# A change to a kernel

A Trainium2 kernel in raw Bass. Each change is traced through the code before it is run; then its result is given, and at the end why.

## The inputs

From the reference program:

~~~python
D_MODEL = 1024
BATCH = 1
SEQ = 256
DEPTH = 1
HEAD_DIM = 64
N_HEADS_MOBA = 8
N_HEADS_RWKV = 8
W_MOBA = N_HEADS_MOBA * HEAD_DIM
W_RWKV = N_HEADS_RWKV * HEAD_DIM
MOBA_BLOCK = 256
MOBA_TOPK = 3
Q_CHUNK = 32
NUM_BUCKETS = 32
MAX_DISTANCE = 1024
D_FF = 2816
DECAY_LORA = 64
AAA_LORA = 64
GATE_LORA = 160
RMS_EPS = 1e-6
GN_EPS = HEAD_DIM * 1e-5
IN_COLS = 3 * W_MOBA + 3 * W_RWKV + 2 * D_MODEL
kernel_name = "hybrid_moba_rwkv7_macaron"
_drawn_inputs = setup_inputs
def setup_inputs(seed: int = 0) -> dict:
    key = jax.random.key(seed)
    ks = iter(jax.random.split(key, 48))
    L, D = DEPTH, D_MODEL
    nrm = lambda shape, s: s * jax.random.normal(next(ks), shape, jnp.float32)
    uni = lambda shape, lo, hi: jax.random.uniform(next(ks), shape, jnp.float32, lo, hi)
    return {
        "x": jax.random.normal(next(ks), (BATCH, SEQ, D), jnp.float32),
        "rel_bias": nrm((NUM_BUCKETS, N_HEADS_MOBA), 0.1),
        "norm_ffn1": 1.0 + nrm((L, D), 0.05),
        "ffn1_gate": _dense(next(ks), (L, D, D_FF), D),
        "ffn1_up": _dense(next(ks), (L, D, D_FF), D),
        "ffn1_down": _dense(next(ks), (L, D_FF, D), D_FF),
        "norm_mix": 1.0 + nrm((L, D), 0.05),
        "w_in": _dense(next(ks), (L, D, IN_COLS), D),
        "mix_rkv": uni((L, 3, W_RWKV), 0.0, 1.0),
        "mix_wag": uni((L, 3, D), 0.0, 1.0),
        "w_lora_a": _dense(next(ks), (L, D, DECAY_LORA), D),
        "w_lora_b": _dense(next(ks), (L, DECAY_LORA, W_RWKV), DECAY_LORA, 0.1),
        "w0": uni((L, W_RWKV), -6.5, -1.5),
        "a_lora_a": _dense(next(ks), (L, D, AAA_LORA), D),
        "a_lora_b": _dense(next(ks), (L, AAA_LORA, W_RWKV), AAA_LORA, 0.1),
        "a0": nrm((L, W_RWKV), 0.1),
        "g_lora_a": _dense(next(ks), (L, D, GATE_LORA), D),
        "g_lora_b": _dense(next(ks), (L, GATE_LORA, W_RWKV), GATE_LORA),
        "k_k": 0.85 + nrm((L, W_RWKV), 0.05),
        "k_a": 1.0 + nrm((L, W_RWKV), 0.05),
        "r_k": nrm((L, N_HEADS_RWKV, HEAD_DIM), 0.1),
        "ln_x_w": 1.0 + nrm((L, W_RWKV), 0.05),
        "ln_x_b": nrm((L, W_RWKV), 0.02),
        "proj_a": _dense(next(ks), (L, W_MOBA, D), W_MOBA),
        "proj_b": _dense(next(ks), (L, W_RWKV, D), W_RWKV),
        "w_out": _dense(next(ks), (L, D, D), D),
        "norm_ffn2": 1.0 + nrm((L, D), 0.05),
        "ffn2_gate": _dense(next(ks), (L, D, D_FF), D),
        "ffn2_up": _dense(next(ks), (L, D, D_FF), D),
        "ffn2_down": _dense(next(ks), (L, D_FF, D), D_FF),
        "norm_final": 1.0 + nrm((D,), 0.05),
    }
def setup_inputs(seed=0):
    import zlib
    import numpy as np
    out = dict(_drawn_inputs(seed))
    spreads = {}
    factors = {'rel_bias': 6.669,
     'w_lora_a': 8.0,
     'w_lora_b': 8.0,
     'a_lora_a': 4.762,
     'a_lora_b': 4.783,
     'a0': 4.563,
     'k_k': 5.559,
     'k_a': 3.994,
     'ln_x_w': 4.118,
     'ln_x_b': 8.0,
     'norm_ffn2': 2.935}
    for name, (base, spread) in spreads.items():
        noise = np.random.default_rng([zlib.crc32(name.encode()), seed]).standard_normal(out[name].shape)
        drawn = base * np.exp(spread * noise) if base else spread * noise
        out[name] = __import__('jax').numpy.asarray(drawn.astype(out[name].dtype))
    for name, factor in factors.items():
        out[name] = (out[name] * factor).astype(out[name].dtype)
    return out
~~~

## The kernel

This version passes the check below. Parts that the changes do not touch are left out, as marked.

~~~python
from contextlib import ExitStack
import concourse.bass as bass
from concourse import mybir
import numpy as np
F32 = mybir.dt.float32
F32R = mybir.dt.float32r
ALU = mybir.AluOpType
ACT = mybir.ActivationFunctionType
P = 128
T = 256
D = 1024
KD = D // P
FF = 2816
FT = FF // P
W = 256
H = 8
HD = 64
WM = H * HD
HT = WM // P
C = 64
NCH = T // C
DL, AL, GL = 64, 64, 160
NB, MAXD = 32, 1024
RMS_EPS = 1e-6
GN_EPS = HD * 1e-5
NEG = -1e30
KS = (7, 7, 8)
NDOWN = len(KS) * D // W
EXP_HALF = float(np.exp(-0.5))
N_FFN1 = 0
N_DOWN1 = N_FFN1 + 2 * FF // W
N_RKV = N_DOWN1 + NDOWN
N_QK = N_RKV + 3 * WM // W
N_V = N_QK + 2 * WM // W
N_GATE = N_V + WM // W
N_PROJ = N_GATE + 2 * D // W
N_OUT = N_PROJ + D // W
N_FFN2 = N_OUT + D // W
N_DOWN2 = N_FFN2 + 2 * FF // W
N_ALL = N_DOWN2 + NDOWN
VECS = {}
# ... lines 42 to 45 left out
NVEC = sum(c for _, c in VECS.values())
CONSTS = ("ident", "flip", "mean_d", "head_sum", "head_mean")
CCOL = {name: i * P for i, name in enumerate(CONSTS)}
CHUNK = ("sui", "low_a", "low_r", "g2", "lev2", "lev4", "lev8", "lev16", "lev32")
KCOL = {name: len(CONSTS) * P + i * C for i, name in enumerate(CHUNK)}
C_SUI, C_EPS = KCOL["sui"], len(CONSTS) * P + len(CHUNK) * C
C_HOT = C_EPS + 2
C_NEG = C_HOT + 384
C_ALL = C_NEG + 384
# ... lines 55 to 79 left out
    c[:H, C_NEG:C_NEG + 384] = np.where(dist < 0, NEG, 0.0)[None, :]
    return c
SIGNALS = """
x_in0 x_in1 vec_in ident_in const_in gain1_in gain1_T gain1_ready vecT x_T x_loaded vec_ready
hi_ready lo_ready multiplied
sq_one sq_sum last_sq mean_sq rms_ready rstd_ready gained hhi_ready hlo_ready h_ready
gate_taken up_taken silu_done hid_prod hid_hi hid_lo down_first x_ffn_even x_ffn_odd
bias_row bias_row_sb bias_out bias_in bias_flip bias_ready
lora_in pads_zero h_diff xw_ready xa_ready xg_ready
mix_taken gate_sigmoid
tw_done ta_done tg_done tw_ready ta_ready tg_ready
z_done a_done g_done sig_w a_ready g_ready decay_ready scan_inputs
dve_chain kk_sq_in kk_sq kk_ss kk_norm kk_inv kk_spread kk_scaled rkk_ready rkk_sum rk_wide rk_spread bonus_done
ab_ready v_ready kc_ready
s_done logits negmax exp_done prob_ready pt_done pt_ready pv_done ya_hi ya_lo
vt_done vt_ready tok_done tok_ready
aa_pair tt_pair kt_pair n_masked n_ready tt_masked tt_eye nr_raw kk_raw nr_ready kk_ready
u_done t_done iu_ready x_done x_ready g_ready2 inv_done inv_ready
x1_done x1_ready as_done as_ready as_ready_act rh_done rh_ready in_done phi_done phi_ready psi_ready y_in
st_done st_ready y_done y_ready gmean gdiff gsq gvar gstd gscale gspread yb_ready yb_hi yb_lo
proj_a pa_hi pa_lo merged m_hi m_lo x_mix
final_T final_copied final_copied_act out_stored
""".split()
def trunk(nc, A, consts, out):
    bias_dram = nc.dram_tensor("bias_rows", (H, 384), F32, kind="Internal").ap()
    with ExitStack() as ctx:
        def sb(name, shape, dt=F32, scope=ctx):
            return scope.enter_context(nc.sbuf_tensor(name, shape, dt))
        sg = {n: ctx.enter_context(nc.semaphore(n)) for n in SIGNALS}
        w_landed = [ctx.enter_context(nc.semaphore(f"w_landed{i}")) for i in range(2)]
        two = [ctx.enter_context(nc.psum_tensor(f"two{i}", [P, 2, 512], F32)) for i in range(4)]
        bank = [two[i // 2][:, i % 2] for i in range(8)]
        raw = [sb(f"w_raw{i}", [P, KD, W]) for i in range(2)]
        whi = [sb(f"w_hi{i}", [P, KD, W], F32R) for i in range(2)]
        wlo = [sb(f"w_lo{i}", [P, KD, W], F32R) for i in range(2)]
# ... lines 115 to 122 left out
        def mat(name):
            return cst[:, CCOL[name]:CCOL[name] + P]
        def inner(name):
            return cst[:, KCOL[name]:KCOL[name] + C].unsqueeze(1).to_broadcast([P, H, C])
        def inner4(name):
            return cst[:, KCOL[name]:KCOL[name] + C].unsqueeze(1).unsqueeze(1).to_broadcast([P, 2, HT, C])
        def joined(t):
            return t.rearrange("p s j t -> p (s j) t")
        def half_banks(i):
            return two[i][:, :, 0:HT * C].rearrange("p s (j t) -> p s j t", t=C)
        def paired(i, kind):
            return two[i][:].rearrange("p s (j a t) -> p a s j t", j=HT, a=2)[:, kind]
        ident, flip = mat("ident"), mat("flip")
        rstd2 = rstd[:, 0:T].unsqueeze(1).to_broadcast([P, 2, T])
        def v(name, i):
            return vec[:, VECS[name][0] + i:VECS[name][0] + i + 1]
        with ExitStack() as sc:
            h_f = sb("h_f", [P, KD, T], scope=sc)
            hhi_f = sb("hhi_f", [P, KD, T], F32R, scope=sc)
            hlo_f = sb("hlo_f", [P, KD, T], F32R, scope=sc)
            silu = sb("silu", [P, 2, T], scope=sc)
            prod = sb("prod", [P, 2, T], scope=sc)
            hid_hi = sb("hid_hi_t", [P, FT, T], F32R, scope=sc)
            hid_lo = sb("hid_lo_t", [P, FT, T], F32R, scope=sc)
            out_tok = sb("out_tok", [P, 2, D], scope=sc)
            x_tok = sb("x_tok", [P, 2, D], scope=sc)
            vec_rows = sb("vec_rows", [NVEC, P], scope=sc)
            rel = sb("rel", [NB, H], scope=sc)
        with ExitStack() as mix:
            def mb(name, shape, dt=F32, scope=mix):
                return sb(name, shape, dt, scope)
# ... lines 154 to 162 left out
            AR = mb("AR", [P, 2, HT, T])
# ... lines 164 to 204 left out
            with ExitStack() as sc:
# ... lines 206 to 208 left out
                NR = mb("NR", [P, 2, 2, 2, HT, C], scope=sc)
                KK = mb("KK", [P, 2, 2, 2, HT, C], scope=sc)
                G = mb("G", [P, 2, 2, HT, C], scope=sc)
                TI = mb("TI", [P, 2, 2, 2, HT, C], scope=sc)
                TT, IU = TI[:, 0], TI[:, 1]
# ... lines 214 to 216 left out
                AX = mb("AX", [P, 2, H, P], scope=sc)
                AS = TI[:].rearrange("p a J s j t -> p (a J s j t)").rearrange("p (J h n) -> p J h n", J=2, n=P)
                gs = mb("gs", [P, 2, 2 * H], scope=sc)
                gx = mb("gx", [P, HT, P], scope=sc)
            with ExitStack() as sc:
                ybhi = mb("ybhi", [P, HT, T], F32R, scope=sc)
                yblo = mb("yblo", [P, HT, T], F32R, scope=sc)
                pa = mb("pa", [P, 2, 2, T], scope=sc)
                mg = mb("mg", [P, KD, T], scope=sc)
                mhi = mb("mhi", [P, KD, T], F32R, scope=sc)
                mlo = mb("mlo", [P, KD, T], F32R, scope=sc)
        h_m1 = h_m[:, :, 1:T + 1]
        NORM_BANKS = ((4, 5), (6, 7))
        FINAL = ((0, 1), (5, 6))
        yy = r
        gate_w = [A["ffn1_gate"][0].rearrange("(c p) f -> p c f", p=P),
                  A["ffn2_gate"][0].rearrange("(c p) f -> p c f", p=P)]
        up_w = [A["ffn1_up"][0].rearrange("(c p) f -> p c f", p=P),
                A["ffn2_up"][0].rearrange("(c p) f -> p c f", p=P)]
        down_w = [A["ffn1_down"][0].rearrange("(c p) f -> p c f", p=P),
# ... lines 237 to 241 left out
        FFN = ((0, N_FFN1, N_DOWN1), (1, N_FFN2, N_DOWN2))
        NG = FF // W
        def vector_rows(engine, name, signal):
            (at, cols), src = VECS[name], A[name]
            flat = {1: "d -> d", 2: "l d -> (l d)", 3: "l a d -> (l a d)"}[len(src.shape)]
            src = (src if len(src.shape) == 1 else src.rearrange(flat)).rearrange("(c p) -> c p", p=P)
            engine.dma_start(vec_rows[at:at + cols, :], src).then_inc(signal, 16)
        block = ctx.enter_context(nc.Block())
        @block.sync
        def _(sp):
            def load(n, half, slot, src, kts=KD, first=0):
                if not isinstance(n, int) or n >= 2:
                    sp.wait_ge(sg["lo_ready"], n - 1)
                sp.dma_start(raw[slot][:, first:first + kts], src).then_inc(w_landed[slot], 16)
            xs = A["x"][0].rearrange("(j p) d -> p j d", p=P)
            sp.dma_start(cst[:, 0:P], consts[:, 0:P]).then_inc(sg["ident_in"], 16)
# ... lines 258 to 305 left out
        def landings(n):
            return n // 2 + 1 + max(0, min(n // 2, N_OUT // 2 - 1) - N_PROJ // 2 + 1)
# ... lines 308 to 344 left out
            def mixed(which, dst, signal):
                for c in range(KD):
                    nc.gpsimd.tensor_scalar(dst[:, c], diff[:, c], v("mix_wag", which * KD + c), None,
                                            ALU.mult).then_inc(signal, 1)
                pool.wait_ge(signal, KD)
                nc.gpsimd.tensor_tensor(dst, dst, h_m[:, :, 1:T + 1], ALU.add).then_inc(signal, 1)
# ... lines 351 to 372 left out
        def _(act):
            def hi(n, half, slot, kts=KD):
                act.wait_ge(w_landed[slot], 16 * half)
                if not isinstance(n, int) or n >= 2:
                    act.wait_ge(sg["multiplied"], n - 1)
                nc.scalar.activation(whi[slot][:, 0:kts], raw[slot][:, 0:kts], ACT.Copy).then_inc(sg["hi_ready"], 1)
            def hi_at(n, kts=KD):
                hi(n, landings(n), n % 2, kts)
            def rms_root(q, cols=slice(0, T + 2)):
                act.wait_ge(sg["mean_sq"], q + 1)
                nc.scalar.activation(rstd[:, cols], bank[4][:, cols], ACT.Sqrt,
                                     bias=cst[:, C_EPS:C_EPS + 1]).then_inc(sg["rms_ready"], 1)
            def h_hi(q, j, src, dst):
                act.wait_ge(sg["gained"], q * KD + 2 * j + 2)
                nc.scalar.activation(dst[:, 2 * j:2 * j + 2], src[:, 2 * j:2 * j + 2],
                                     ACT.Copy).then_inc(sg["hhi_ready"], 1)
            def ffn(f, base, down):
                extra = EXTRA2 if f else 0
                g0 = NG * f
                def body(i, nexts):
                    nexts[0]()
                    act.wait_ge(sg["gate_taken"], i + (g0 + 1))
                    nc.scalar.activation(silu[:], silu[:], ACT.Silu).then_inc(sg["silu_done"], 1)
                    nexts[1]()
                    act.wait_ge(sg["hid_prod"], i + (g0 + 1))
                    nc.scalar.activation(hid_hi[:, bass.ds(i * 2, 2)], prod[:], ACT.Copy).then_inc(sg["hid_hi"], 1)
                def nexts(i):
                    return [lambda s=s: hi(2 * i + (base + 2 + s), i + (base // 2 + 2 + extra), s) for s in range(2)]
                body(0, nexts(0))
                with act.Fori(1, NG - 1) as i:
                    body(i, nexts(i))
                body(NG - 1, [lambda s=s: hi(down + s, down // 2 + 1 + extra, s) for s in range(2)])
                for s in range(NDOWN):
                    if s == NDOWN - 1 and f == 0:
                        h_hi(1, 3, h_m1, hhi_m)
                    if s + 2 < NDOWN:
                        hi(down + s + 2, (down + s + 2) // 2 + 1 + extra, s % 2, KS[(s + 2) % 3])
                    elif f == 0:
                        hi(down + s + 2, (down + s + 2) // 2 + 1, s % 2)
                    if s % 3 == 2 and s < NDOWN - 1 and f == 0:
                        h_hi(1, s // 3, h_m1, hhi_m)
# ... lines 414 to 419 left out
            act.wait_ge(sg["vecT"], 1)
            nc.scalar.activation(vec[:, KD:NVEC], bank[5][:, KD:NVEC], ACT.Copy).then_inc(sg["vec_ready"], 1)
            ffn(0, N_FFN1, N_DOWN1)
            def attend(i):
                if 1 <= i <= H:
# ... lines 425 to 427 left out
                    nc.scalar.activation(pt[:, (i - 1) % 2], bank[2 + (i - 1) % 2][:, 0:3 * P],
                                         ACT.Copy).then_inc(sg["pt_ready"], 1)
                if i < H:
                    act.wait_ge(sg["negmax"], i + 1)
# ... lines 432 to 497 left out
            def norm_square(J):
                ts = slice(J * P, (J + 1) * P)
                act.wait_ge(sg["gdiff"], J + 1)
                nc.scalar.activation(tmp[:, :, ts], yy[:, :, ts], ACT.Square).then_inc(sg["gsq"], 1)
            def norm_root(J):
                act.wait_ge(sg["gvar"], J + 1)
                nc.scalar.activation(gs[:, J, 0:H], bank[NORM_BANKS[J][1]][:, 0:H], ACT.Sqrt,
                                     bias=cst[:, C_EPS + 1:C_EPS + 2]).then_inc(sg["gstd"], 1)
# ... lines 506 to 550 left out
            def hi_half(c, half):
                if half == 0:
                    act.wait_ge(w_landed[c % 2], 16 * landings(N_PROJ + c))
                    act.wait_ge(sg["proj_a"], c - 1)
                else:
                    act.wait_ge(sg["multiplied"], N_PROJ + c - 1)
                ks_ = slice(half * HT, (half + 1) * HT)
                nc.scalar.activation(whi[c % 2][:, ks_], raw[c % 2][:, ks_],
                                     ACT.Copy).then_inc(sg["hi_ready"] if half else sg["pa_hi"], 1)
# ... lines 560 to 577 left out
            ffn(1, N_FFN2, N_DOWN2)
            act.wait_ge(sg["x_ffn_odd"], 1 + KD)
            nc.scalar.activation(prod[:], x[:, KD - 2:KD], ACT.Square).then_inc(sg["last_sq"], 1)
            rms_root(3, slice(T, T + 2))
            act.wait_ge(sg["rstd_ready"], 4)
# ... lines 583 to 587 left out
        def _(dve):
            chain = [0]
            def link(ins):
                chain[0] += 1
                ins.then_inc(sg["dve_chain"], 1)
                dve.wait_ge(sg["dve_chain"], chain[0])
            def lo(n, slot, kts=KD):
                dve.wait_ge(sg["hi_ready"], n + 1)
                nc.vector.tensor_tensor(wlo[slot][:, 0:kts], raw[slot][:, 0:kts],
                                        whi[slot][:, 0:kts].bitcast(F32), ALU.subtract).then_inc(sg["lo_ready"], 1)
            GAINS = ("norm_ffn1", "norm_mix", "norm_ffn2", "norm_final")
            def gain(q, j, dst):
                for m in range(2):
                    nc.vector.tensor_scalar(dst[:, 2 * j + m], x[:, 2 * j + m], v(GAINS[q], 2 * j + m), None,
                                            ALU.mult).then_inc(sg["gained"], 1)
            def h_lo(q, j, src, hh, hl):
                dve.wait_ge(sg["hhi_ready"], 4 * q + j + 1)
                nc.vector.tensor_tensor(hl[:, 2 * j:2 * j + 2], src[:, 2 * j:2 * j + 2],
                                        hh[:, 2 * j:2 * j + 2].bitcast(F32), ALU.subtract).then_inc(sg["hlo_ready"], 1)
            def inverse_rms(q, cols=slice(0, T + 2)):
                dve.wait_ge(sg["rms_ready"], q + 1)
                nc.vector.reciprocal(rstd[:, cols], rstd[:, cols]).then_inc(sg["rstd_ready"], 1)
                dve.wait_ge(sg["rstd_ready"], q + 1)
            def ffn(f, base, down):
                g0 = NG * f
                def body(i, nexts):
                    dve.wait_ge(sg["multiplied"], i * 2 + (base + 1))
                    if not isinstance(i, int) or i + g0 > 0:
                        dve.wait_ge(sg["hid_prod"], i + g0)
                    nc.vector.tensor_tensor(silu[:], bank[0][:].rearrange("p (m t) -> p m t", m=2), rstd2,
                                            ALU.mult).then_inc(sg["gate_taken"], 1)
                    nexts[0]()
                    dve.wait_ge(sg["multiplied"], i * 2 + (base + 2))
                    if not isinstance(i, int) or i + g0 > 0:
                        dve.wait_ge(sg["hid_lo"], i + g0)
                    nc.vector.tensor_tensor(prod[:], bank[1][:].rearrange("p (m t) -> p m t", m=2), rstd2,
                                            ALU.mult).then_inc(sg["up_taken"], 1)
                    dve.wait_ge(sg["up_taken"], i + (g0 + 1))
                    dve.wait_ge(sg["silu_done"], i + (g0 + 1))
                    nc.vector.tensor_tensor(prod[:], silu[:], prod[:], ALU.mult).then_inc(sg["hid_prod"], 1)
                    nexts[1]()
                    dve.wait_ge(sg["hid_hi"], i + (g0 + 1))
                    nc.vector.tensor_tensor(hid_lo[:, bass.ds(i * 2, 2)], prod[:],
                                            hid_hi[:, bass.ds(i * 2, 2)].bitcast(F32),
                                            ALU.subtract).then_inc(sg["hid_lo"], 1)
                def nexts(i):
                    return [lambda s=s: lo(2 * i + (base + 2 + s), s) for s in range(2)]
                body(0, nexts(0))
                with dve.Fori(1, NG - 1) as i:
                    body(i, nexts(i))
                body(NG - 1, [lambda s=s: lo(down + s, s) for s in range(2)])
                q, hv = 2 * f + 1, (h_m1, h_f)[f]
                for s in range(NDOWN):
                    j = s // 3
                    if s == NDOWN - 1 and f == 0:
                        h_lo(q, j, hv, hhi_m, hlo_m)
                    if s + 2 < NDOWN or f == 0:
                        lo(down + s + 2, s % 2, KS[(s + 2) % 3] if s + 2 < NDOWN else KD)
                    if s % 3 == 1:
                        for m in range(2):
                            if m == 0:
                                dve.wait_ge(sg["down_first"], j + f * (D // W) + 1)
                            else:
                                dve.wait_ge(sg["multiplied"], down + 3 * j + 3)
                            nc.vector.scalar_tensor_tensor(out=x[:, 2 * j + m], in0=bank[2 + m][:, 0:T], scalar=0.5,
                                                           in1=x[:, 2 * j + m], op0=ALU.mult, op1=ALU.add)\
                                .then_inc((sg["x_ffn_even"], sg["x_ffn_odd"])[m], 1)
                        for signal in ("x_ffn_even", "x_ffn_odd"):
                            dve.wait_ge(sg[signal], j + f * (D // W) + 2)
                        gain(q, j, hv)
                    if s % 3 == 2 and s < NDOWN - 1 and f == 0:
                        h_lo(q, j, hv, hhi_m, hlo_m)
            nc.vector.memset(idle[:, 0:1], 0.0).then_inc(sg["x_ffn_even"], 1)
            nc.vector.memset(idle[:, 1:2], 0.0).then_inc(sg["x_ffn_odd"], 1)
            for q in range(4):
                dve.wait_ge(sg["x_T"], q + 1)
# ... lines 664 to 677 left out
            nc.vector.tensor_tensor(bias_sb[:], bank[6][0:H, 0:384], cst[0:H, C_NEG:C_NEG + 384],
                                    ALU.add).then_inc(sg["bias_row_sb"], 1)
            dve.wait_ge(sg["vec_ready"], 1)
            ffn(0, N_FFN1, N_DOWN1)
            link(nc.vector.memset(h_m[:, :, 0:1], 0.0))
            inverse_rms(1)
            dve.wait_ge(sg["hlo_ready"], 8)
            nc.vector.tensor_tensor(h_m1, h_m1, rstd[:, 0:T].unsqueeze(1).to_broadcast([P, KD, T]),
                                    ALU.mult).then_inc(sg["h_ready"], 1)
            def take(c):
                dve.wait_ge(sg["multiplied"], N_RKV + c + 1)
                src = bank[c % 2][:].rearrange("p (m t) -> p m t", m=2)
                if c in (10, 11):
# ... lines 691 to 701 left out
            def shift_mix(which, dst, chunk):
                dve.wait_ge(sg["mix_taken"], chunk)
                src = rkv[:, which * HT:(which + 1) * HT]
                link(nc.vector.tensor_tensor(kt[:], src[:, :, 0:T], src[:, :, 1:T + 1], ALU.subtract))
                for j in range(HT):
                    last = nc.vector.scalar_tensor_tensor(out=dst[:, j], in0=kt[:, j], scalar=v("mix_rkv", which * HT + j),
                                                          in1=src[:, j, 1:T + 1], op0=ALU.mult, op1=ALU.add)
                link(last)
# ... lines 710 to 840 left out
            def norm_centre(J):
                ts = slice(J * P, (J + 1) * P)
                dve.wait_ge(sg["gmean"], J + 1)
                nc.vector.tensor_tensor(yy[:, :, ts], yy[:, :, ts],
                                        bank[NORM_BANKS[J][0]][:].rearrange("p (j t) -> p j t", j=HT),
                                        ALU.subtract).then_inc(sg["gdiff"], 1)
            def norm_scale(J):
                dve.wait_ge(sg["gstd"], J + 1)
                link(nc.vector.reciprocal(gs[:, J, H:2 * H], gs[:, J, 0:H]))
                nc.vector.tensor_copy(gx[:].rearrange("p j (a n) -> p (j a) n", a=2),
                                      gs[:, J, H:2 * H].unsqueeze(2).to_broadcast([P, H, HD])).then_inc(sg["gscale"], 1)
            def norm_apply(J):
                ts = slice(J * P, (J + 1) * P)
                dve.wait_ge(sg["gspread"], J + 1)
                link(nc.vector.tensor_tensor(yy[:, :, ts], yy[:, :, ts],
                                             bank[NORM_BANKS[J][0]][:].rearrange("p (j t) -> p j t", j=HT), ALU.mult))
                dve.wait_ge(sg["bonus_done"], 3)
                for j in range(HT):
                    last = nc.vector.scalar_tensor_tensor(out=yy[:, j, ts], in0=yy[:, j, ts], scalar=v("ln_x_w", j),
                                                          in1=k[:, j, ts], op0=ALU.mult, op1=ALU.add)
                link(last)
                dve.wait_ge(sg["g_ready"], 2)
                nc.vector.tensor_tensor(kt[:, :, ts], yy[:, :, ts], gg[:, :, ts], ALU.mult).then_inc(sg["yb_ready"], 1)
# ... lines 864 to 897 left out
            def state_step(q):
                dve.wait_ge(sg["psi_ready"], 2)
                dve.wait_ge(sg["st_done"], q)
                for b in range(2):
                    bs = slice(64 * b, 64 * b + 64)
                    nc.vector.tensor_tensor(state[bs, q - 1], psi[bs, q % 2, q // 2],
                                            bank[b][bs, 0:HT * C].rearrange("p (j n) -> p j n", n=C),
                                            ALU.add).then_inc(sg["st_ready"], 1)
            def y_state(q, where):
                dve.wait_ge(sg["y_in"], 2)
                dve.wait_ge(sg["y_done"], q)
                for b in range(2):
                    bs = slice(64 * b, 64 * b + 64)
                    ys = yy[bs, :, q * C:(q + 1) * C]
                    nc.vector.tensor_tensor(ys, two[where][bs, b, 0:HT * C].rearrange("p (j t) -> p j t", t=C), ys,
                                            ALU.add).then_inc(sg["y_ready"], 1)
# ... lines 914 to 931 left out
            def gated_a(c):
                dve.wait_ge(sg["proj_a"], c + 1)
                link(nc.vector.tensor_tensor(pa[:, c % 2], gates[:, 2 * c:2 * c + 2], bank2(2 * (c % 2)), ALU.mult))
            def lo_half(c, half):
                if half == 0:
                    dve.wait_ge(sg["pa_hi"], c - 1)
                else:
                    dve.wait_ge(sg["hi_ready"], N_PROJ + c + 1)
                ks_ = slice(half * HT, (half + 1) * HT)
                nc.vector.tensor_tensor(wlo[c % 2][:, ks_], raw[c % 2][:, ks_], whi[c % 2][:, ks_].bitcast(F32),
                                        ALU.subtract).then_inc(sg["lo_ready"] if half else sg["pa_lo"], 1)
            gated_a(0)
            gated_a(1)
            lo_half(2, 0)
            lo_half(3, 0)
            for c in range(4):
                if c >= 2:
                    gated_a(c)
                dve.wait_ge(sg["multiplied"], N_PROJ + c + 1)
                link(nc.vector.tensor_tensor(mg[:, 2 * c:2 * c + 2], gates[:, KD + 2 * c:KD + 2 * c + 2],
                                             bank2(2 * (c % 2) + 1), ALU.mult))
                nc.vector.tensor_tensor(mg[:, 2 * c:2 * c + 2], mg[:, 2 * c:2 * c + 2], pa[:, c % 2],
                                        ALU.add).then_inc(sg["merged"], 1)
                if c < 2:
                    lo_half(c + 2, 1)
                if c == 2:
                    lo(N_PROJ + c + 2, c % 2)
                dve.wait_ge(sg["m_hi"], c + 1)
                nc.vector.tensor_tensor(mlo[:, 2 * c:2 * c + 2], mg[:, 2 * c:2 * c + 2],
                                        mhi[:, 2 * c:2 * c + 2].bitcast(F32), ALU.subtract).then_inc(sg["m_lo"], 1)
                if c == 3:
                    lo(N_PROJ + c + 2, c % 2)
            for c in range(4):
                dve.wait_ge(sg["multiplied"], N_OUT + c + 1)
                nc.vector.tensor_tensor(x[:, 2 * c:2 * c + 2], x[:, 2 * c:2 * c + 2], bank2(4 + c % 2),
                                        ALU.add).then_inc(sg["x_mix"], 1)
                dve.wait_ge(sg["x_mix"], c + 1)
                gain(2, c, h_f)
                if c == 3:
                    h_lo(2, c, h_f, hhi_f, hlo_f)
                lo(N_OUT + c + 2, c % 2)
# ... lines 973 to 982 left out
        def _(pe):
            mm = nc.tensor.matmul
            def part(dst, lhsT, rhs, start=False):
                return mm(dst, lhsT, rhs, start=start, stop=True, skip_group_check=True)
            def three(dst, slot, k_, cols, xh, xl, start, stop):
                mm(dst, whi[slot][:, k_, cols], xl, start=start, stop=False)
                mm(dst, wlo[slot][:, k_, cols], xh, start=False, stop=False)
                return mm(dst, whi[slot][:, k_, cols], xh, start=False, stop=stop)
            def mean_square(q, cols=True):
                pe.wait_ge(sg["sq_sum"], 4 * q + (4 if cols else 3))
                if cols:
                    for a in range(2):
                        part(bank[4][:, 0:T], mat("mean_d"), sqsum[:, a], a == 0)
                sums = [sqsum[:, 0], sqsum[:, 1]]
                if not cols:
                    pe.wait_ge(sg["last_sq"], 1)
                    sums += [prod[:, 0], prod[:, 1]]
                for j in range(2):
                    for a, total in enumerate(sums):
                        last = part(bank[4][:, T + j:T + j + 1], total[:, j * P:(j + 1) * P],
                                    mat("mean_d")[:, 0:1], not cols and a + j == 0)
                last.then_inc(sg["mean_sq"], 1)
            def columns(dst, slot, hh, hl, q=None, ks=range(KD)):
                for m in range(2):
                    if q is not None and m == 1:
                        mean_square(q)
                    for c in ks:
                        if q is not None and m == 0 and c % 2 == 0:
                            pe.wait_ge(sg["hlo_ready"], 4 * q + c // 2 + 1)
                        last = three(dst[:, m * T:(m + 1) * T], slot, c, slice(m * P, (m + 1) * P),
                                     hh[:, c], hl[:, c], c == ks[0], c == ks[-1])
                return last
            def ffn(f, base, down, q):
                g0 = NG * f
                def chunk(i, s, q_=None):
                    pe.wait_ge(sg["lo_ready"], 2 * i + (base + 1 + s))
                    if not isinstance(i, int) or i + g0 > 0:
                        pe.wait_ge((sg["gate_taken"], sg["up_taken"])[s], i + g0)
                    columns(bank[s], s, hhi_f, hlo_f, q_).then_inc(sg["multiplied"], 1)
                chunk(0, 0, q)
                if f == 0:
                    pe.wait_ge(sg["vec_in"], 16 * len(VECS))
                    nc.tensor.transpose(bank[5][:, 0:NVEC], vec_rows[:], ident[0:NVEC, 0:NVEC]).then_inc(sg["vecT"], 1)
                    mm(bank[6][0:H, 0:384], rel[:], cst[0:NB, C_HOT:C_HOT + 384], start=True, stop=True)\
                        .then_inc(sg["bias_row"], 1)
                chunk(0, 1)
                with pe.Fori(1, NG) as i:
                    chunk(i, 0)
                    chunk(i, 1)
                with pe.Fori(0, D // W // 2) as jp:
                    for t in range(6):
                        part_, s, half = t % 3, t % 2, t // 3
                        k0 = sum(KS[:part_])
                        pe.wait_ge(sg["lo_ready"], 6 * jp + (down + t + 1))
                        pe.wait_ge(sg["hid_lo"], g0 + (k0 + KS[part_] + 1) // 2)
                        for m in range(2):
                            if part_ == 0:
                                pe.wait_ge((sg["x_ffn_even"], sg["x_ffn_odd"])[m], 2 * jp + (f * (D // W) + half + 1))
                            for c in range(KS[part_]):
                                last = three(bank[2 + m][:, 0:T], s, c, slice(m * P, (m + 1) * P),
                                             hid_hi[:, k0 + c], hid_lo[:, k0 + c],
                                             k0 + c == 0, k0 + c == FT - 1)
                            if part_ == 2 and m == 0:
                                last.then_inc(sg["down_first"], 1)
                        last.then_inc(sg["multiplied"], 1)
            pe.wait_ge(sg["ident_in"], 16)
            for q in range(4):
                pe.wait_ge(sg[f"x_in{q // 2}"], 16)
# ... lines 1051 to 1060 left out
            def product(c, s, q=None):
                pe.wait_ge(sg["lo_ready"], N_RKV + c + 1)
                if not isinstance(c, int) or c >= 2:
                    pe.wait_ge(sg["mix_taken"], c - 1)
                columns(bank[s], s, hhi_m, hlo_m, q).then_inc(sg["multiplied"], 1)
            product(0, 0, 1)
            product(1, 1)
# ... lines 1068 to 1070 left out
            def lora_in(dst, w, xs, rows):
                for c in range(KD):
                    last = mm(dst, w[:, c, rows], xs[:, c], start=c == 0, stop=c == KD - 1)
                return last
# ... lines 1075 to 1094 left out
            def head_sums(dst, src):
                for J in range(2):
                    for j in range(HT):
                        last = part(dst[:, J * H + 2 * j:J * H + 2 * j + 2], src[:, j, J * P:(J + 1) * P],
                                    mat("head_sum")[:, 0:P:HD], J + j == 0)
                return last
            def spread(b, src):
                flat = src[:].rearrange("p j t -> p (j t)")
                for J in range(2):
                    for j in range(HT):
                        last = nc.tensor.transpose(bank[b + j // 2][:, (j % 2) * T + J * P:(j % 2) * T + (J + 1) * P],
                                                   flat[:, J * WM + j * P:J * WM + (j + 1) * P], ident)
                return last
# ... lines 1108 to 1193 left out
            def norm_mean(J):
                pe.wait_ge(sg["y_ready"], 4 * J + 2)
                mm(bank[NORM_BANKS[J][0]][:], mat("head_mean"), yy[:, :, J * P:(J + 1) * P], start=True,
                   stop=True).then_inc(sg["gmean"], 1)
            def norm_var(J):
                pe.wait_ge(sg["gsq"], J + 1)
                for j in range(HT):
                    last = part(bank[NORM_BANKS[J][1]][:, 2 * j:2 * j + 2], tmp[:, j, J * P:(J + 1) * P],
                                mat("head_mean")[:, 0:P:HD], j == 0)
                last.then_inc(sg["gvar"], 1)
            def norm_spread(J):
                pe.wait_ge(sg["gscale"], J + 1)
                for j in range(HT):
                    last = nc.tensor.transpose(bank[NORM_BANKS[J][0]][:, j * P:(j + 1) * P], gx[:, j], ident)
                last.then_inc(sg["gspread"], 1)
# ... lines 1209 to 1212 left out
            def halves(i):
                return slice(64 * i, 64 * i + 64)
            def slots(J):
                for j in range(HT):
                    for par in range(2):
                        for c in range(2):
                            cols = slice((2 * J + c) * C, (2 * J + c + 1) * C)
                            yield j, par, c, cols
            def pair(J, i, lhs, out_cols):
                for j, par, c, cols in slots(J):
                    last = part(two[i][halves(c), par, j * P:(j + 1) * P], lhs[halves(par), j, cols],
                                AR[halves(par), :, j, cols], j == 0)
                return last
# ... lines 1226 to 1311 left out
            def start_of(q, b, j):
                return psi[halves(b), 0, 0, j] if q == 1 else state[halves(b), q - 2, j]
# ... lines 1314 to 1333 left out
            def proj_a(c, m):
                if m == 0 and c < 2:
                    pe.wait_ge(sg["lo_ready"], N_PROJ + c + 1)
                if m == 0 and c >= 2:
                    pe.wait_ge(sg["pa_lo"], c - 1)
                    pe.wait_ge(sg["merged"], c - 1)
                s = c % 2
                for j in range(HT):
                    last = three(bank[2 * s][:, m * T:(m + 1) * T], s, j, slice(m * P, (m + 1) * P),
                                 yahi[:, j], yalo[:, j], j == 0, j == HT - 1)
                if m == 1:
                    last.then_inc(sg["proj_a"], 1)
            norm_mean(0)
            norm_mean(1)
# ... lines 1348 to 1356 left out
            for c in range(4):
# ... lines 1358 to 1362 left out
                for m in range(2):
                    for j in range(HT):
                        last = three(bank[2 * s + 1][:, m * T:(m + 1) * T], s, HT + j, slice(m * P, (m + 1) * P),
                                     ybhi[:, j], yblo[:, j], j == 0, j == HT - 1)
                last.then_inc(sg["multiplied"], 1)
            for c in range(4):
                pe.wait_ge(sg["lo_ready"], N_OUT + c + 1)
                if c >= 2:
                    pe.wait_ge(sg["x_mix"], c - 1)
                for m in range(2):
                    for k_ in range(KD):
                        if c == 0 and m == 0 and k_ % 2 == 0:
                            pe.wait_ge(sg["m_lo"], k_ // 2 + 1)
                        last = three(bank[4 + c % 2][:, m * T:(m + 1) * T], c % 2, k_, slice(m * P, (m + 1) * P),
                                     mhi[:, k_], mlo[:, k_], k_ == 0, k_ == KD - 1)
                last.then_inc(sg["multiplied"], 1)
            ffn(1, N_FFN2, N_DOWN2, 2)
            for g in range(2):
                for i in range(4):
                    c = 4 * g + i
                    pe.wait_ge(sg["gained"], 3 * KD + c // 2 * 2 + 2)
# ... lines 1384 to 1388 left out
_INS = ("x", "rel_bias", "norm_ffn1", "ffn1_gate", "ffn1_up", "ffn1_down", "norm_mix", "w_in", "mix_rkv",
# ... lines 1390 to 1392 left out
def kernel(**inputs):
# ... lines 1394 to 1397 left out
    for name in _INS:
        a = np.ascontiguousarray(inputs[name])
        arrays[f"in_{name}"] = a
        args[name] = nc.dram_tensor(f"in_{name}", a.shape, mybir.dt.from_np(a.dtype), kind="ExternalInput").ap()
    arrays["in_consts"] = shape_constants()
    consts = nc.dram_tensor("in_consts", (P, C_ALL), F32, kind="ExternalInput").ap()
    out = nc.dram_tensor("out_x", (1, T, D), F32, kind="ExternalOutput").ap()
# ... lines 1405 to 1408 left out
~~~

## The check

Each version is built for the chip and then run in the instruction-level simulator with its race detector on. The run must end, and the outputs must be finite and agree with the reference within bounds. A version can fail by a data race, a semaphore race, a deadlock, NaN or inf, wrong values, a read of memory that it has not written, or a refusal by the build. The simulator fills memory that was never written with NaN and refuses most reads of bytes that still belong to an earlier tile.

## Change 1, to the kernel above

~~~diff
--- before.py
+++ after.py
@@ -83,7 +83,7 @@
 x_in0 x_in1 vec_in ident_in const_in gain1_in gain1_T gain1_ready vecT x_T x_loaded vec_ready
 hi_ready lo_ready multiplied
 sq_one sq_sum last_sq mean_sq rms_ready rstd_ready gained hhi_ready hlo_ready h_ready
-gate_taken up_taken silu_done hid_prod hid_hi hid_lo down_first x_ffn_even x_ffn_odd
+gate_low gate_summed gate_taken up_low up_summed up_taken silu_done hid_prod hid_hi hid_lo down_first x_low x_ffn_even x_ffn_odd
 bias_row bias_row_sb bias_out bias_in bias_flip bias_ready
 lora_in pads_zero h_diff xw_ready xa_ready xg_ready
 mix_taken gate_sigmoid
@@ -97,7 +97,7 @@
 u_done t_done iu_ready x_done x_ready g_ready2 inv_done inv_ready
 x1_done x1_ready as_done as_ready as_ready_act rh_done rh_ready in_done phi_done phi_ready psi_ready y_in
 st_done st_ready y_done y_ready gmean gdiff gsq gvar gstd gscale gspread yb_ready yb_hi yb_lo
-proj_a pa_hi pa_lo merged m_hi m_lo x_mix
+proj_a pa_hi pa_lo merged m_hi m_lo x_mix_low x_mix
 final_T final_copied final_copied_act out_stored
 """.split()
 def trunk(nc, A, consts, out):
@@ -138,12 +138,13 @@
             return vec[:, VECS[name][0] + i:VECS[name][0] + i + 1]
         with ExitStack() as sc:
             h_f = sb("h_f", [P, KD, T], scope=sc)
-            hhi_f = sb("hhi_f", [P, KD, T], F32R, scope=sc)
-            hlo_f = sb("hlo_f", [P, KD, T], F32R, scope=sc)
+            h_pair = sb("h_pair", [P, 2, KD, T], F32R, scope=sc)
+            hlo_f, hhi_f = h_pair[:, 0], h_pair[:, 1]
             silu = sb("silu", [P, 2, T], scope=sc)
             prod = sb("prod", [P, 2, T], scope=sc)
-            hid_hi = sb("hid_hi_t", [P, FT, T], F32R, scope=sc)
-            hid_lo = sb("hid_lo_t", [P, FT, T], F32R, scope=sc)
+            low = sb("low", [P, 2, 2, T], scope=sc)
+            hid_pair = sb("hid_pair", [P, 2, FT, T], F32R, scope=sc)
+            hid_lo, hid_hi = hid_pair[:, 0], hid_pair[:, 1]
             out_tok = sb("out_tok", [P, 2, D], scope=sc)
             x_tok = sb("x_tok", [P, 2, D], scope=sc)
             vec_rows = sb("vec_rows", [NVEC, P], scope=sc)
@@ -223,11 +224,11 @@
                 yblo = mb("yblo", [P, HT, T], F32R, scope=sc)
                 pa = mb("pa", [P, 2, 2, T], scope=sc)
                 mg = mb("mg", [P, KD, T], scope=sc)
-                mhi = mb("mhi", [P, KD, T], F32R, scope=sc)
-                mlo = mb("mlo", [P, KD, T], F32R, scope=sc)
+                m_pair = mb("m_pair", [P, 2, KD, T], F32R, scope=sc)
+                mlo, mhi = m_pair[:, 0], m_pair[:, 1]
         h_m1 = h_m[:, :, 1:T + 1]
         NORM_BANKS = ((4, 5), (6, 7))
-        FINAL = ((0, 1), (5, 6))
+        FINAL = ((0, 1), (2, 3))
         yy = r
         gate_w = [A["ffn1_gate"][0].rearrange("(c p) f -> p c f", p=P),
                   A["ffn2_gate"][0].rearrange("(c p) f -> p c f", p=P)]
@@ -390,9 +391,13 @@
                 extra = EXTRA2 if f else 0
                 g0 = NG * f
                 def body(i, nexts):
+                    act.wait_ge(sg["multiplied"], i * 2 + (base + 1))
+                    nc.scalar.activation(low[:, 0], two[0][:, :, 0:T], ACT.Copy).then_inc(sg["gate_low"], 1)
                     nexts[0]()
                     act.wait_ge(sg["gate_taken"], i + (g0 + 1))
                     nc.scalar.activation(silu[:], silu[:], ACT.Silu).then_inc(sg["silu_done"], 1)
+                    act.wait_ge(sg["multiplied"], i * 2 + (base + 2))
+                    nc.scalar.activation(low[:, 1], two[1][:, :, 0:T], ACT.Copy).then_inc(sg["up_low"], 1)
                     nexts[1]()
                     act.wait_ge(sg["hid_prod"], i + (g0 + 1))
                     nc.scalar.activation(hid_hi[:, bass.ds(i * 2, 2)], prod[:], ACT.Copy).then_inc(sg["hid_hi"], 1)
@@ -611,17 +616,21 @@
             def ffn(f, base, down):
                 g0 = NG * f
                 def body(i, nexts):
-                    dve.wait_ge(sg["multiplied"], i * 2 + (base + 1))
+                    dve.wait_ge(sg["gate_low"], i + (g0 + 1))
                     if not isinstance(i, int) or i + g0 > 0:
                         dve.wait_ge(sg["hid_prod"], i + g0)
-                    nc.vector.tensor_tensor(silu[:], bank[0][:].rearrange("p (m t) -> p m t", m=2), rstd2,
-                                            ALU.mult).then_inc(sg["gate_taken"], 1)
+                    nc.vector.tensor_tensor(silu[:], two[0][:, :, T:2 * T], low[:, 0], ALU.add)\
+                        .then_inc(sg["gate_summed"], 1)
+                    dve.wait_ge(sg["gate_summed"], i + (g0 + 1))
+                    nc.vector.tensor_tensor(silu[:], silu[:], rstd2, ALU.mult).then_inc(sg["gate_taken"], 1)
                     nexts[0]()
-                    dve.wait_ge(sg["multiplied"], i * 2 + (base + 2))
+                    dve.wait_ge(sg["up_low"], i + (g0 + 1))
                     if not isinstance(i, int) or i + g0 > 0:
                         dve.wait_ge(sg["hid_lo"], i + g0)
-                    nc.vector.tensor_tensor(prod[:], bank[1][:].rearrange("p (m t) -> p m t", m=2), rstd2,
-                                            ALU.mult).then_inc(sg["up_taken"], 1)
+                    nc.vector.tensor_tensor(prod[:], two[1][:, :, T:2 * T], low[:, 1], ALU.add)\
+                        .then_inc(sg["up_summed"], 1)
+                    dve.wait_ge(sg["up_summed"], i + (g0 + 1))
+                    nc.vector.tensor_tensor(prod[:], prod[:], rstd2, ALU.mult).then_inc(sg["up_taken"], 1)
                     dve.wait_ge(sg["up_taken"], i + (g0 + 1))
                     dve.wait_ge(sg["silu_done"], i + (g0 + 1))
                     nc.vector.tensor_tensor(prod[:], silu[:], prod[:], ALU.mult).then_inc(sg["hid_prod"], 1)
@@ -649,7 +658,12 @@
                                 dve.wait_ge(sg["down_first"], j + f * (D // W) + 1)
                             else:
                                 dve.wait_ge(sg["multiplied"], down + 3 * j + 3)
-                            nc.vector.scalar_tensor_tensor(out=x[:, 2 * j + m], in0=bank[2 + m][:, 0:T], scalar=0.5,
+                            nc.vector.scalar_tensor_tensor(out=x[:, 2 * j + m], in0=bank[4 + m][:, 0:T], scalar=0.5,
+                                                           in1=x[:, 2 * j + m], op0=ALU.mult, op1=ALU.add)\
+                                .then_inc(sg["x_low"], 1)
+                        for m in range(2):
+                            dve.wait_ge(sg["x_low"], 2 * j + m + f * KD + 1)
+                            nc.vector.scalar_tensor_tensor(out=x[:, 2 * j + m], in0=bank[4 + m][:, T:2 * T], scalar=0.5,
                                                            in1=x[:, 2 * j + m], op0=ALU.mult, op1=ALU.add)\
                                 .then_inc((sg["x_ffn_even"], sg["x_ffn_odd"])[m], 1)
                         for signal in ("x_ffn_even", "x_ffn_odd"):
@@ -963,7 +977,10 @@
                     lo(N_PROJ + c + 2, c % 2)
             for c in range(4):
                 dve.wait_ge(sg["multiplied"], N_OUT + c + 1)
-                nc.vector.tensor_tensor(x[:, 2 * c:2 * c + 2], x[:, 2 * c:2 * c + 2], bank2(4 + c % 2),
+                nc.vector.tensor_tensor(x[:, 2 * c:2 * c + 2], x[:, 2 * c:2 * c + 2], two[2 + c % 2][:, :, 0:T],
+                                        ALU.add).then_inc(sg["x_mix_low"], 1)
+                dve.wait_ge(sg["x_mix_low"], c + 1)
+                nc.vector.tensor_tensor(x[:, 2 * c:2 * c + 2], x[:, 2 * c:2 * c + 2], two[2 + c % 2][:, :, T:2 * T],
                                         ALU.add).then_inc(sg["x_mix"], 1)
                 dve.wait_ge(sg["x_mix"], c + 1)
                 gain(2, c, h_f)
@@ -988,6 +1005,9 @@
                 mm(dst, whi[slot][:, k_, cols], xl, start=start, stop=False)
                 mm(dst, wlo[slot][:, k_, cols], xh, start=False, stop=False)
                 return mm(dst, whi[slot][:, k_, cols], xh, start=False, stop=stop)
+            def halves_of(dst, slot, k_, cols, pair, start):
+                part(dst[:, T:2 * T], wlo[slot][:, k_, cols], pair[:, 1], start)
+                return part(dst, whi[slot][:, k_, cols], pair)
             def mean_square(q, cols=True):
                 pe.wait_ge(sg["sq_sum"], 4 * q + (4 if cols else 3))
                 if cols:
@@ -1017,8 +1037,15 @@
                 def chunk(i, s, q_=None):
                     pe.wait_ge(sg["lo_ready"], 2 * i + (base + 1 + s))
                     if not isinstance(i, int) or i + g0 > 0:
-                        pe.wait_ge((sg["gate_taken"], sg["up_taken"])[s], i + g0)
-                    columns(bank[s], s, hhi_f, hlo_f, q_).then_inc(sg["multiplied"], 1)
+                        pe.wait_ge((sg["gate_summed"], sg["up_summed"])[s], i + g0)
+                    for m in range(2):
+                        if q_ is not None and m == 1:
+                            mean_square(q_)
+                        for c in range(KD):
+                            if q_ is not None and m == 0 and c % 2 == 0:
+                                pe.wait_ge(sg["hlo_ready"], 4 * q_ + c // 2 + 1)
+                            last = halves_of(bank[2 * s + m], s, c, slice(m * P, (m + 1) * P), h_pair[:, :, c], c == 0)
+                    last.then_inc(sg["multiplied"], 1)
                 chunk(0, 0, q)
                 if f == 0:
                     pe.wait_ge(sg["vec_in"], 16 * len(VECS))
@@ -1039,9 +1066,8 @@
                             if part_ == 0:
                                 pe.wait_ge((sg["x_ffn_even"], sg["x_ffn_odd"])[m], 2 * jp + (f * (D // W) + half + 1))
                             for c in range(KS[part_]):
-                                last = three(bank[2 + m][:, 0:T], s, c, slice(m * P, (m + 1) * P),
-                                             hid_hi[:, k0 + c], hid_lo[:, k0 + c],
-                                             k0 + c == 0, k0 + c == FT - 1)
+                                last = halves_of(bank[4 + m], s, c, slice(m * P, (m + 1) * P),
+                                                 hid_pair[:, :, k0 + c], k0 + c == 0)
                             if part_ == 2 and m == 0:
                                 last.then_inc(sg["down_first"], 1)
                         last.then_inc(sg["multiplied"], 1)
@@ -1373,8 +1399,8 @@
                     for k_ in range(KD):
                         if c == 0 and m == 0 and k_ % 2 == 0:
                             pe.wait_ge(sg["m_lo"], k_ // 2 + 1)
-                        last = three(bank[4 + c % 2][:, m * T:(m + 1) * T], c % 2, k_, slice(m * P, (m + 1) * P),
-                                     mhi[:, k_], mlo[:, k_], k_ == 0, k_ == KD - 1)
+                        last = halves_of(two[2 + c % 2][:, m], c % 2, k_, slice(m * P, (m + 1) * P),
+                                         m_pair[:, :, k_], k_ == 0)
                 last.then_inc(sg["multiplied"], 1)
             ffn(1, N_FFN2, N_DOWN2, 2)
             for g in range(2):
~~~

### Trace

1. Hunks in order.
   - Signals: adds gate_low, gate_summed, up_low, up_summed, x_low, x_mix_low.
   - Buffers: `h_pair`, `hid_pair` and `m_pair` (lo at index 0, hi at 1) replace separate tensors. `low` [P,2,2,T] is new, 4096 bytes per partition.
   - `FINAL` second pair goes from banks 5,6 to 2,3.
   - ACT ffn body: two copies of the low column halves of `two[0]` and `two[1]`.
   - DVE ffn body: add, then scale by `rstd2`.
   - DVE down: four adds from banks 4,5. DVE out projection: two adds from `two[2 + c % 2]`.
   - PE: `halves_of`; chunks in banks 0..3, down in 4,5, out projection in 4..7.

2. Arithmetic of `halves_of`. The first matmul writes `dst[:, T:2 * T]` with wlo·hi. The second writes all 512 columns with whi against `pair` = (lo, hi). Columns 0:256 hold whi·lo; columns 256:512 hold wlo·hi + whi·hi. The two halves add up to the three products of `three`. The value is the same up to summation order.

3. Does the half never started hold stale sums? At c=0 the start matmul touches only columns 256..511. The Trainium skill's PSUM page says that the first flag clears the written-bits of the whole 2 KiB bank, and that a later matmul decides element by element. The second matmul therefore overwrites 0..255 and adds on 256..511. At c=1 all bits are set and both halves accumulate. `part` passes `skip_group_check=True`. In down, start is `k0 + c == 0`, once per j; parts 1 and 2 (k0=7, 14) continue in the same bank, and PE issues nothing else into it between them.

4. Operand legality. The output is 512 fp32 values, exactly one bank, and the moving operand [P,2,256] has 512 columns, the allowed maximum. `bank[2 * s + m]` gives 0,1,2,3; `two[2 + c % 2][:, m]` gives 4,5 or 6,7. The ACT copy is [P,2,256] to [P,2,256]. Each DVE add has one PSUM input and one SBUF input. The scale takes two SBUF inputs starting at partition 0. The pairs are F32R and are written under their aliases `hlo_f, hhi_f`, `hid_lo, hid_hi` and `mlo, mhi`, whose indices match the lo/hi order.

5. Ffn loop, first trip (f=0, i=0). PE chunk 0 raises `multiplied` to 1. ACT waits for base+1=1, copies, and makes gate_low 1. DVE waits for 1, adds (gate_summed 1), waits, scales (gate_taken 1). ACT applies Silu, waits for multiplied 2, copies `low[:, 1]`, up_low 1. DVE adds and scales, up_taken 1.
   - Cycle? PE chunk(0,1) needs lo_ready 2, supplied before the body. DVE `lo(2)` needs ACT `hi(2)`, which needs multiplied 1 and stands before the gate_taken wait. `hi(3)` needs multiplied 2, already waited for. No instruction waits on a later one here.

6. Middle trip i=5 and last trip i=10. Can ACT overwrite `low[:, 0]` while DVE reads it? ACT waits for multiplied 11, PE's chunk(5,0), which waited for gate_summed 5, DVE's fifth add. The chain closes the overwrite, and up_summed does the same for `low[:, 1]`. Can PE write banks 0,1 under ACT's read? gate_summed follows DVE's gate_low wait, so both readers are done. At i=10 the same counts give 21 and 10. For f=1, g0=11: chunk(0,0) waits for gate_summed 11, the total of the first ffn.
   - Bank conflict between ACT and DVE? DVE reads `two[0]` only after gate_low and `two[1]` only after up_low. While ACT reads `two[1]`, DVE can be in `lo`, in SBUF.

7. `silu` and `prod`. The first add into `silu` waits for hid_prod i+g0, the previous product. The add into `prod` waits for hid_lo i+g0, whose producer waited for ACT's hid_hi. The in-place scalings wait for gate_summed and up_summed.

8. Down, j=0. PE fills bank 4 and raises down_first; DVE reads `bank[4][:, 0:T]` while PE writes bank 5, another bank. After multiplied, DVE reads bank 5 low, then 4 high (x_low at least 1), then 5 high (x_low at least 2). x_ffn_even now rises on the high read. PE at j=1 waits for 2, the memset plus one. For j=3, f=1: x_low waits 8+6+1=15 and 16, matching totals; x_ffn waits are 4+1+2+1=8, reached after j=2.

9. Bank 4 also carries `mean_square`, and bank 5 the vector transpose. ACT's read of bank 5 gives vec_ready, waited for by DVE before `ffn(0, ...)`, and down waits for hid_lo, so it is later. ACT's square-root read of bank 4 produces the rstd that the chunks need. For q=1, `product(0, 0, 1)` first waits for hlo_ready up to 8, which follows gains after both x_ffn waits, so banks 4,5 are drained. For q=3, last_sq needs x_ffn_odd 9, the last high read; the earlier bank 4 read precedes it, since the skill's TensorE page calls the Vector queue strict FIFO.

10. Out projection. c=0 and c=2 use banks 4,5; c=1 and c=3 use 6,7. PE at c=2 waits for x_mix 1, raised on the high read, after x_mix_low 1. Are banks 6,7 free at c=1? Their norm readers lead to yb_ready and thence to the projection, finished before `m_lo`. `mean_square(2)` in bank 4 sits behind the hlo_ready waits, which need all four x_mix steps.

11. Banks 2,3 in chunk(0,1). In ffn 2 their last readers are the merged products, before m_lo 4. In ffn 1 the start-up transposes are left out; hlo_ready 4 requires all of x to have been copied and gained. `FINAL` banks 0..3 were last read before the final hid_lo; down now occupies 4,5, away from them. The copies out of FINAL are left out.

12. Space and aliasing. The ffn scope comes to 24576+4096+4096+45056+16384+512+32 = 94752 bytes, 4 KiB more. The full total cannot be formed. h_f and the h pair keep their combined 24 KiB; hid and the token buffers shift by 4 KiB over mix buffers whose declarations are left out. `low` in ffn 2 is first written after its chunk(0,0), behind the whole out projection.

13. Forecast. No fault was found in printed lines. The riskiest access is the full-bank matmul onto half-cleared, half-set bits, closed by the per-element rule of step 3. Next comes the reuse of bank 4, closed by the x_ffn and hlo_ready chain. The remaining doubt is the shifted aliasing in omitted lines. A pass is expected.

Verdict before the run: it passes the check (chance of passing: 85 in 100).

### Result

The version passed the check. It also gave the right result on a Trainium2 chip.

## Why change 1 passed

A near version failed with a data race:

~~~text
PsumBankConflict: PSUM bank conflict (core 0): DVE READ(two2) and the earlier PE WRITE(two2) both use PSUM bank 5, partitions 0-31, and nothing orders them: the earlier instruction is PE instruction #4502 and engine DVE is only synchronized with PE instructions through #4491.
Prior Instruction I-5165 :  PE Matmult wait:S[gained]>=30 out=[dt.float32@two2_set+640:[[1024, 128], [1, 128]]] in=[dt.float32@cst_set:[[1986, 128], [1, 128]], dt.float32@h_f_set+1280:[[2048, 128], [1, 128]]] start_tensor_calc=True stop_tensor_calc=True is_transpose=True tile_size=(128, 128) tile_position=(0, 0) 
[cut]
~~~

From that version to this one:

~~~diff
--- before.py
+++ after.py
@@ -229,5 +229,5 @@
         h_m1 = h_m[:, :, 1:T + 1]
         NORM_BANKS = ((4, 5), (6, 7))
-        FINAL = ((0, 1), (5, 6))
+        FINAL = ((0, 1), (2, 3))
         yy = r
         gate_w = [A["ffn1_gate"][0].rearrange("(c p) f -> p c f", p=P),
~~~

The place most easily broken is the final transposes, which start before the last down-projection reads are done. For c=4 and c=5, `pe.wait_ge(sg["gained"], 3 * KD + c // 2 * 2 + 2)` gives 30. That covers the gains of j=0, 1 and 2, not the j=3 reads of `bank[4 + m]`. The change moves the down sums to banks 4 and 5.

`FINAL = ((0, 1), (2, 3))` keeps the transposes off them. Banks 2 and 3 are last read by ACT's copy of `two[1]` and DVE's add raising `up_summed`. In the third down part, PE waits for `hid_lo` at 11+(14+8+1)//2 = 22. That value follows both reads, since DVE waits for `up_low` first.

The near version kept (5, 6). Its message names `S[gained]>=30` on a PE transpose to `two2_set+640`, which is bank 5, column 128, so c=5. The conflicting DVE read of bank 5 has no id in the cut text; it is likely a j=3 read of `bank[5]`. In the earlier passing kernel, down used `bank[2 + m]`, so bank 5 was free of it.

The deciding rule is from the PSUM page and the message: two engines on one bank and quadrant need an order, whatever the columns.

The trace in hindsight. The forecast was right. Step 11 decided it: `FINAL` banks 0 to 3 "were last read before the final hid_lo", and down occupies 4 and 5. It did not work out the `gained` wait of 30 that would have raced with bank 5, and step 13 ranked other accesses as riskier. The recounts agree: `x_low` 15 and 16, PE's last `x_ffn` wait 8, ffn scope 94752 bytes. Left-out lines carried part of step 5 (the first `lo_ready`), step 10 (the lead-out of banks 6 and 7), step 11 (start-up transposes and copies out of `FINAL`) and step 12 (aliasing). The pass settles those doubts for the simulator, and the correct chip result agrees.

To carry over. When a change moves accumulators to other PSUM banks, list every later user of the new banks and check that its wait covers the last read there, especially where a wait, such as `gained` at 30, deliberately lets work start before the last group.
